# A change to a kernel

A Trainium2 kernel in raw Bass. Each change is traced through the code before it is run; then its result is given, and at the end why.

## The inputs

From the reference program:

~~~python
D_MODEL = 1024
BATCH = 1
SEQ = 1024
DEPTH = 1
HEAD_DIM = 64
N_DIFF_HEADS = 4
DIFF_V_DIM = 2 * HEAD_DIM
N_SB_HEADS = 8
DIFF_QK_WIDTH = N_DIFF_HEADS * 2 * HEAD_DIM
DIFF_V_WIDTH = N_DIFF_HEADS * DIFF_V_DIM
SB_WIDTH = N_SB_HEADS * HEAD_DIM
MIX_WIDTH = DIFF_V_WIDTH + SB_WIDTH
QKV_WIDTH = 2 * DIFF_QK_WIDTH + DIFF_V_WIDTH + 3 * SB_WIDTH
QKV_SPLITS = (DIFF_QK_WIDTH, 2 * DIFF_QK_WIDTH, 2 * DIFF_QK_WIDTH + DIFF_V_WIDTH,
              2 * DIFF_QK_WIDTH + DIFF_V_WIDTH + SB_WIDTH,
              2 * DIFF_QK_WIDTH + DIFF_V_WIDTH + 2 * SB_WIDTH)
D_FF = 2816
CONV_WIDTH = 3
N_BUCKETS = 32
MAX_DISTANCE = 128
Q_BLOCK = 128
RMS_EPS = 1e-6
N_Q_HEADS = 8
N_KV_HEADS = 2
WINDOW = 128
ATTN_BLOCK = WINDOW
ROPE_THETA = 10000.0
MLSTM_HEADS = 4
MLSTM_HEAD_DIM = 128
MLSTM_CHUNK = 64
CONV_WIDTH_2 = 4
D_FF_2 = -(-8 * D_MODEL // (3 * 256)) * 256
NORM_EPS = 1e-6
ATTN_Q_WIDTH = N_Q_HEADS * HEAD_DIM
ATTN_KV_WIDTH = N_KV_HEADS * HEAD_DIM
def setup_inputs(seed=0):
    out = dict(first_inputs(seed))
    for name, value in second_inputs(seed + 1).items():
        if name != "x":
            out[name + "_2"] = value
    return out
def setup_inputs(seed=0):
    import zlib
    import numpy as np
    out = dict(_drawn_inputs(seed))
    spreads = {}
    factors = {'lambda_q1': 3.807,
     'lambda_k1': 2.765,
     'lambda_q2': 36.486,
     'conv_b': 6.666,
     'b_ada_2': 2.702,
     'g_pre_mix_2': 3.89,
     'g_post_mix_2': 4.034,
     'conv_b_2': 64.0,
     'attn_sinks_2': 60.403,
     'mlstm_norm_w_2': 5.517,
     'g_pre_ffn_2': 3.221,
     'g_post_ffn_2': 4.134}
    for name, (base, spread) in spreads.items():
        noise = np.random.default_rng([zlib.crc32(name.encode()), seed]).standard_normal(out[name].shape)
        drawn = base * np.exp(spread * noise) if base else spread * noise
        out[name] = __import__('jax').numpy.asarray(drawn.astype(out[name].dtype))
    for name, factor in factors.items():
        out[name] = (out[name] * factor).astype(out[name].dtype)
    return out
~~~

## The kernel

This version passes the check below. Parts that the changes do not touch are left out, as marked.

~~~python
import math
from contextlib import ExitStack
from collections import namedtuple
import numpy as np
import concourse.bass as bass
from concourse import mybir
F32 = mybir.dt.float32
F32R = mybir.dt.float32r
I32 = mybir.dt.int32
ALU = mybir.AluOpType
ACT = mybir.ActivationFunctionType
AX = mybir.AxisListType.X
P = 128
S = 1024
D = 1024
HALF = 512
KT = D // P
NB = S // P
DFF = 2816
NJ = DFF // P
# ... lines 21 to 31 left out
NL, ND = NJ - 2, NJ - 3
N_QKV, N_WO, N_FFN, N_PROJ, N_GATE, N_EARLY, N_BR, N_OUT = 24, 15, 3 * NJ + 11, 23, 16, 8, 8, 16
C_QKV = 0
C_WO = C_QKV + N_QKV
C_FFN1 = C_WO + N_WO
# ... lines 37 to 41 left out
C_OUT = C_BR + N_BR
C_FFN2 = C_OUT + N_OUT
N_CHUNKS = C_FFN2 + N_FFN
RAW = 2
SL = 3
# ... lines 47 to 85 left out
def build(nc, A):
    ctx = ExitStack()
    with ctx:
        at = [-(-nc.sbuf_base // 32) * 32]
        def place(name, shape, dt=F32, offset=None):
            if offset is None:
                offset = at[0]
                at[0] += -(-4 * int(np.prod(shape[1:])) // 32) * 32
            return nc.alloc_sbuf_tensor_at(name, shape, dt, offset=offset, align_bytes=32)
        raw = place("raw", [P, RAW, 1024])
        wh = place("wh", [P, SL, 1024], F32R)
        wl = place("wl", [P, SL, 1024], F32R)
        HH_AT = at[0]
        hh = place("hh", [P, KT, S], F32R)
        hl = place("hl", [P, KT, S], F32R)
        hhf = place("hhf", [P, KT, S], F32, HH_AT)
        hlf = place("hlf", [P, KT, S], F32, HH_AT + 4 * KT * S)
        hh_read = hh[:].bitcast(F32)
        ARENA = 26 * S + 64
        ARENA_AT = at[0]
        arena = place("arena", [P, ARENA])
        ah = place("ah", [P, KT, S], F32R, ARENA_AT)
# ... lines 108 to 114 stand in the diff
        modc = place("modc", [P, 48])
        foldc = place("foldc", [P, 32])
        small = place("small", [P, P])
        dsm = place("dsm", [P, 64])
        ps = ctx.enter_context(nc.psum_tensor("ps", [P, 8 * HALF], F32))
        def T(n, k=1):
            return arena[:, n * S:(n + k) * S]
# ... lines 122 to 127 left out
        def bank(b, n=1):
            return ps[:, b * HALF:(b + n) * HALF]
# ... lines 130 to 145 left out
        gate0 gate1 b_sg b_a b_m b_s b_hi b_lo x2_in out_d
        """.split()
        Z = namedtuple("Semaphores", names)(*[ctx.enter_context(nc.semaphore(n)) for n in names])
        e_dram = nc.dram_tensor("e_scratch", (HD_DIFF, P, ONEHOT_W), F32, kind="Internal").ap()
# ... lines 150 to 155 stand in the diff
        strips = lambda t: [t[:, i * HALF:(i + 1) * HALF] for i in range(t.shape[1] // HALF)]
        NRM1 = NormBuffers(sq=strips(T(16, 2)) + strips(T(21, 2)), rstd=[bank(6), bank(7)], tmp=[[bank(4), bank(5)], strips(T(19, 2))], total=strips(T(23)))
        flat = lambda t: t.rearrange("p f t -> p (f t)")
        SPLIT_H = ([hh[:, f] for f in range(KT)], [hl[:, f] for f in range(KT)])
        SPLIT_A = ([ah[:, f] for f in range(KT)], [al[:, f] for f in range(KT)])
        JOBS, SB_JOBS = 8, 4
        Q_T, K_T = [T(0), T(2)], [T(1), T(3)]
        HV = [T(4 + r).rearrange("p (b n) -> p b n", b=NB) for r in range(2)]
        HVT = T(6)
        O1 = [T(7 + i) for i in range(JOBS)]
        S_U = [T(15), T(16), T(11)]
        S_B = [[T(17), T(18)], [T(19), T(20)]]
        S_AT = [[T(21), T(22)], [T(23), T(24)]]
# ... lines 169 to 222 left out
        def last_turn(s):
            side, lo, hi = turned(s)[-1]
# ... lines 225 to 244 left out
        GATED = [(gated[:, b, 0], gated[:, b, 1]) for b in range(2)]
        CG, CV = [T(20), T(21)], [T(22), T(23)]
# ... lines 247 to 272 left out
        def unit(group, u):
# ... lines 274 to 278 left out
        def unit_chunk(group, u, p):
            i, half = T_UNITS[u]
            c0 = (C_FFN1, C_FFN2)[group // 2]
            return (tail_at(c0) + 7 * half if group % 2 else c0 + 4 * half) + 2 * i + p
# ... lines 283 to 291 left out
        ML_SUBS = [(2 * h + c, h, c, k, max(0, (k - 4 * c) * P)) for h in range(HD_ML) for c in range(2)
# ... lines 293 to 338 left out
        B_G = [[arena[:, R4 + (2 * r + i) * S:R4 + (2 * r + i + 1) * S] for i in range(2)] for r in range(2)]
        B_T = [[arena[:, UNITS_AT + (2 * r + i) * S:UNITS_AT + (2 * r + i + 1) * S] for i in range(2)] for r in range(2)]
        def ffn_gate(c0, j):
            return c0 + 3 * j + 3
        def tail_at(c0):
# ... lines 344 to 349 stand in the diff
            def x_part(first, end, half, sem):
                sp.dma_start(X1.rearrange("p (f t) -> p f t", f=KT)[:, first:end, half_of(half)],
                             A.x.rearrange("f p t -> p f t")[:, first:end, half_of(half)]).then_inc(sem, 16)
            x_part(0, 4, 0, Z.x_in0)
            x_part(4, KT, 0, Z.x_in1)
            for c in range(RAW):
                sp.dma_start(raw[:, c], A.w[c]).then_inc((Z.raw0, Z.raw1)[c], 16)
            x_part(0, KT, 1, Z.x_in2)
            def load(c, s, n):
                sp.wait_ge(Z.split_done, n)
                sp.dma_start(raw[:, s], A.w[bass.ds(c, 1)].rearrange("a p n -> p (a n)")).then_inc(
                    (Z.raw0, Z.raw1)[s], 16)
            def weights(c):
                sp.wait_ge(Z.split_done, c - RAW + 1)
                sp.dma_start(raw[:, c % RAW], A.w[c]).then_inc((Z.raw0, Z.raw1)[c % RAW], 16)
            for c in range(RAW, 6 + RAW):
                weights(c)
            for s in range(FILL_STEPS):
                if s < 48:
                    if s == 0:
                        sp.wait_ge(Z.n_lo, 16)
                    else:
                        sp.wait_ge(Z.mod_acc, s)
                    sp.dma_start(MOD_IN, A.w_ada[s % 8, :, (s // 8) * 1024:(s // 8 + 1) * 1024]).then_inc(Z.mod_in, 16)
                for n in range(6, C_WO + SL):
# ... lines 375 to 386 stand in the diff
                pool.wait_ge((Z.raw0, Z.raw1)[r], loaded)
                pool.sem_inc(Z.pace, 1)
                pool.tensor_copy(wh[:, s], raw[:, r]).then_inc(Z.wt_hi, 1)
                pool.wait_ge(Z.wt_hi, n + 1)
                pool.tensor_tensor(wl[:, s], raw[:, r], wh[:, s].bitcast(F32), ALU.subtract).then_inc(Z.split_done, 1)
            for c in range(6):
                if c >= SL:
                    pool.wait_ge(Z.chunk_done, c - SL + 1)
                split(c % RAW, c % SL, 16 * (c // RAW + 1), c)
            def split_chunks(first, end):
                with pool.Fori(0, (end - first) // (RAW * SL)) as i:
                    for u in range(RAW * SL):
                        c = first + u
                        pool.wait_ge(Z.chunk_done, i * (RAW * SL) + (c - SL + 1))
                        split(c % RAW, c % SL, i * (16 * SL) + 16 * (c // RAW + 1), i * (RAW * SL) + c)
                for c in range(end - (end - first) % (RAW * SL), end):
                    pool.wait_ge(Z.chunk_done, c - SL + 1)
                    split(c % RAW, c % SL, 16 * (c // RAW + 1), c)
# ... lines 405 to 410 left out
            def o_split(i):
                pool.wait_ge(Z.o_norm, 2 * i + 2)
                pool.wait_ge(Z.d_w, A_N - NB - SB_N + i)
                pool.tensor_copy(hh[:, i], O1[i]).then_inc(Z.o_hi, 1)
                pool.wait_ge(Z.o_hi, i + 1)
                pool.tensor_tensor(hl[:, i], O1[i], hh_read[:, i], ALU.subtract).then_inc(Z.o_lo, 1)
            for s in range(FILL_STEPS):
# ... lines 418 to 420 left out
                for n in range(6, C_WO + SL):
                    if split_step(n) == s:
                        pool.wait_ge(Z.chunk_done, n - SL + 1)
                        split(n % RAW, n % SL, 16 * (n // RAW + 1), n)
# ... lines 425 to 431 stand in the diff
                    t = hhf[:, f, quarter(q)]
                    pool.tensor_tensor(t, Q_TMP[q][f // 2], t, ALU.add).then_inc(Z.q_px, 1)
        @block.tensor
        def _(pe):
            def product(out, slot, k, xh, xl, start, stop):
                w = slice(k * P, (k + 1) * P)
                pe.matmul(out, wh[:, slot, w], xh, start=start, stop=False)
                pe.matmul(out, wh[:, slot, w], xl, start=False, stop=False)
                return pe.matmul(out, wl[:, slot, w], xh, start=False, stop=stop)
# ... lines 441 to 491 left out
            def a_scores(s):
# ... lines 493 to 510 left out
                if i < SB_JOBS:
                    for side in range(2):
                        pe.matmul(bank(2 * side, 2)[:, w - P:w], masks[:, 0], masks[:, 1], start=False, stop=True,
                                  skip_group_check=True).then_inc(Z.z_full, 1)
            def a_turn(s, side, lo, hi):
                n = T_AT["a", s, side, lo]
                if job(s) < SB_JOBS:
                    pe.wait_ge(Z.s_a, 2 * s + side + 1)
                    src = S_B[side][s % 2]
                else:
                    pe.wait_ge(Z.d_w, s - SB_N + 1)
                    src = D_P0[s % 3]
# ... lines 523 to 567 left out
            for s in range(A_END):
# ... lines 569 to 579 left out
                for n, turn in enumerate(turning[1:]):
                    count = min(left, -(-left // (len(turning) - n)))
# ... lines 582 to 643 left out
            def last_quarters(c, gate_read, value_read):
                def down(q, f, i):
                    m = KT * q + f
                    if i == 0:
                        if m < 2:
                            pe.wait_ge(Z.t_y, 16 + T_BANK[0].index(Q_BANK[m]) + 1)
                        elif m < 4:
# ... lines 651 to 659 stand in the diff
                    last = product(bank(Q_BANK[m])[:, 0:QUARTER], (c + i) % SL, f, xh[:, quarter(q)], xl[:, quarter(q)], i == 0, i == 2)
                    if i == 2:
                        last.then_inc(Z.t_dn, 1)
                for i in range(3):
                    for f in range(4):
                        down(0, f, i)
# ... lines 666 to 677 left out
            def ffn(c0, use, x, act):
                fb = NL * use
                gate_free = (Z.g_cv, 2) if use == 0 else (Z.g_lin, 1)
                val_free = (Z.v_cv, 2) if use == 0 else (Z.f_prod, 1)
                gate_base, val_base = (0, 0) if use == 0 else (fb, fb)
                def up(j, c):
                    pe.wait_ge(Z.split_done, c + 1)
                    pe.wait_ge(gate_free[0], j * gate_free[1] + gate_base)
                    tile(slot_of[0], 0, x)
                    pe.wait_ge(Z.split_done, c + 2)
                    pe.wait_ge(val_free[0], j * val_free[1] + val_base)
                    tile(slot_of[1], 2, x)
                def down(j, b, c, slot):
                    pe.wait_ge(Z.split_done, c + 1)
                    pe.wait_ge(Z.a_lo, j + (fb + 1))
                    for o in range(16):
                        f, half = o % KT, o // KT
                        pe.wait_ge(Z.dn_free, j * 16 + (16 * ND * use + o + 1))
# ... lines 696 to 705 stand in the diff
                            pe.wait_ge(Z.n_lo, ready + k + 1)
                        last = product(bank(b), c % SL, k, x[0][k][:, half_of(half)], x[1][k][:, half_of(half)], k == 0, k == KT - 1)
# ... lines 708 to 730 left out
                pe.wait_ge(Z.split_done, c0 + 9)
                pe.wait_ge(Z.h_lo, 4 * head + 3)
                for o in range(16):
# ... lines 734 to 736 left out
                    elif o == 2:
                        gate_read(head, 2)
                    elif o == 3:
                        value_read(head, 2)
                    pe.wait_ge(Z.dn_free, 16 * ND * use + o + 1)
                    last = product(bank(4 + o % 4), (c0 + 8) % SL, f, act[0][0][:, t], act[0][1][:, t], True, True)
# ... lines 743 to 759 stand in the diff
                    for f in features:
                        if i == 0:
                            half_free(half, f)
                        last = product(bank(T_BANK[half][f]), c % SL, f, xh[:, half_of(half)], xl[:, half_of(half)], i == 0, i == 2)
# ... lines 764 to 767 left out
                def half_free(half, f):
                    b = T_BANK[half][f]
                    if half == 0 and f < 4:
                        pe.wait_ge(Z.dn_free, 16 * ND * (use + 1) + f + 1)
                    elif half == 0:
                        (gate_read, value_read)[b // 2](tail, b % 2)
                    elif f < 2:
# ... lines 775 to 777 left out
                    elif f < 4:
                        (gate_read, value_read)[f - 2](tail, 3)
                    elif f == 4:
# ... lines 781 to 789 stand in the diff
                low, high = range(4), range(4, KT)
                half_down(0, 0, range(KT))
                half_down(1, 0, low)
                half_down(2, 0, low)
# ... lines 794 to 799 stand in the diff
                gate_read(tail, 2)
                half_tile(tail, 3, 0)
# ... lines 802 to 883 left out
            def m_scores(s):
                w, h, c, k, lo = ML_SUBS[s]
# ... lines 886 to 925 left out
            def w_turn(n, g, jp):
# ... lines 927 to 934 left out
                blocks = range(4 * jp, 4 * jp + 4) if n else range(1, 8, 2)
# ... lines 936 to 970 left out
            for s in range(W_STEPS):
# ... lines 972 to 993 left out
                for i, turn in enumerate(turning[1:]):
                    count = -(-left // (len(turning) - i))
# ... lines 996 to 1021 left out
        def _(act):
# ... lines 1023 to 1092 left out
            def projected(use, y, x, split, shift, first_units):
# ... lines 1094 to 1163 left out
            def fill_out(n):
                i, kind, half = 1 + n // 6, n // 2 % 3, n % 2
                dst = (Q_T[i % 2], K_T[i % 2], HVT)[kind]
# ... lines 1167 to 1180 left out
            def turn_out(s, side, lo, hi):
                act.wait_ge(Z.t_full, T_AT["a", s, side, lo] + 1)
                dst = S_AT[side][s % 2] if job(s) < SB_JOBS else D_WT[s % 2]
# ... lines 1184 to 1189 left out
            def d_exp(s, m):
# ... lines 1191 to 1193 left out
                dst, i = D_P1[s % 2] if m else D_P0[s % 3], 2 * (s % 2) + m
# ... lines 1195 to 1277 left out
            def pace(sem, value):
                act.wait_ge(sem, value)
                act.sem_inc(Z.pace, 1)
# ... lines 1281 to 1497 left out
            def m_weights(steps):
                for s in steps:
                    w, h, c, k, lo = ML_SUBS[s]
# ... lines 1501 to 1610 left out
            def gates_load(f):
                if f >= 2:
                    act.wait_ge(Z.b_m, f - 1)
                act.dma_start(B_G[f % 2][0], sg_dram[4 + f]).then_inc((Z.gate0, Z.gate1)[f % 2], 16)
                act.dma_start(B_G[f % 2][1], sg_dram[12 + f]).then_inc((Z.gate0, Z.gate1)[f % 2], 16)
# ... lines 1616 to 1619 left out
            for f in range(KT):
                act.wait_ge((Z.gate0, Z.gate1)[f % 2], 32 * (f // 2 + 1))
                for i in range(2):
                    act.activation(B_G[f % 2][i], B_G[f % 2][i], ACT.Sigmoid).then_inc(Z.b_sg, 1)
                act.wait_ge(Z.b_s, f + 1)
                act.activation(SPLIT_A[0][f], B_T[f % 2][0], ACT.Copy).then_inc(Z.b_hi, 1)
                if f + 2 < KT:
                    gates_load(f + 2)
            act.preload_act_table_set("natural_log_exp_and_others")
# ... lines 1629 to 1656 stand in the diff
                              hhf[:, first:end, half_of(half)]).then_inc(Z.out_d, 16)
            YF2 = [hlf[:, f] for f in range(KT)]
# ... lines 1659 to 1693 left out
        def _(dve):
# ... lines 1695 to 1707 left out
                def add(f, half):
                    n, total = (KT - 1) * half + f, nrm.rstd[half]
                    dve.wait_ge(Z.n_sq, KT * half + f + 1)
                    if f > 1:
                        dve.wait_ge(Z.n_sum, n - 1)
                    dve.tensor_tensor(nrm.total[half] if f == KT - 1 else total, total, nrm.sq[f], ALU.add).then_inc(Z.n_sum, 1)
# ... lines 1714 to 1726 left out
                            add(f, 1)
            def tail_sum(use, y, half, f):
# ... lines 1729 to 1735 stand in the diff
                dve.wait_ge(Z.r_sq, KT * r + f + 1)
                if f > 1:
# ... lines 1738 to 1740 left out
            def post(use, y, x, gain, r, half, first=0, end=KT):
                t = half_of(half)
                def add(f):
                    dve.wait_ge(Z.f_y, 16 * use + KT * half + f + 1)
                    dve.tensor_tensor(x[f][:, t], post_tmp(use, f), x[f][:, t], ALU.add).then_inc(Z.f_x, 1)
# ... lines 1746 to 1748 left out
                if first == 0 and half and use < 3:
                    dve.wait_ge(Z.n_lo, 16 * (use + 1) + KT)
# ... lines 1751 to 1779 left out
            def unit_low(group, u):
                i, half, t, _, _ = unit(group, u)
                hi, lo = unit_gated(group, u)
                dve.wait_ge(Z.h_hi, 4 * group + u + 1)
                dve.tensor_tensor(lo[:, t], CV[i][:, t], hi[:, t].bitcast(F32), ALU.subtract).then_inc(Z.h_lo, 1)
            def projected(use, y, f_gain, x, n_gain, split, shift):
                r = 4 * use
                for half in range(2):
                    for f in range(1, KT):
                        running_add(r + 2 * half, half, f)
                    for f in range(KT):
                        post(use, y, x, f_gain, r + 2 * half, half, f, f + 1)
                        if f >= 2:
                            running_add(r + 2 * half + 1, half, f - 1)
                    running_add(r + 2 * half + 1, half, KT - 1)
                    norm(use + 1, x, n_gain, r + 2 * half + 1, split, shift, half)
# ... lines 1796 to 1916 left out
            def down_sums(y, j, use, c):
                dve.wait_ge(Z.dn_free, j * 16 + (16 * ND * use + 4))
                for o in range(16):
                    f, half = o % KT, o // KT
                    if o < 15:
                        dve.wait_ge(Z.dn_done, j * 15 + (15 * ND * use + o + 1))
                    else:
                        dve.wait_ge(Z.chunk_done, c + 1)
                    t = y[f][:, half * HALF:(half + 1) * HALF]
                    dve.tensor_tensor(t, bank(4 + o % 4), t, ALU.add).then_inc(Z.dn_free, 1)
# ... lines 1927 to 1935 left out
            def unit_taps(group, u, p):
# ... lines 1937 to 1939 left out
                src = bank(banks[p])
# ... lines 1941 to 2074 left out
            for n in range(N_PROJ):
# ... lines 2076 to 2109 left out
                if 14 <= n < 19:
                    i = n - 14
                    dst = T(i)
# ... lines 2113 to 2120 left out
            def m_diag(s):
                w, h, c, k, lo = ML_SUBS[s]
# ... lines 2123 to 2227 left out
            for f in range(KT):
# ... lines 2229 to 2235 left out
                dve.wait_ge(Z.b_a, f + 1)
                dve.wait_ge(Z.b_m, f + 1)
                dve.tensor_tensor(t, t, u, ALU.add).then_inc(Z.b_s, 1)
                dve.wait_ge(Z.b_hi, f + 1)
                dve.tensor_tensor(SPLIT_A[1][f], t, SPLIT_A[0][f].bitcast(F32), ALU.subtract).then_inc(Z.b_lo, 1)
            Y2t, X2t = [T(16 + f) for f in range(KT)], [hhf[:, f] for f in range(KT)]
            YF2 = [hlf[:, f] for f in range(KT)]
            dve.wait_ge(Z.x2_in, 16)
            projected(2, Y2t, lambda f: foldc[:, 16 + f:17 + f], X2t, lambda f: foldc[:, 24 + f:25 + f], SPLIT_A, 24)
            def ffn2_step(j, b, c, sums):
                sums()
                dve.wait_ge(Z.g_lin, j + (NL + 1))
                dve.wait_ge(Z.chunk_done, c + 2)
                dve.tensor_tensor(CV[b], bank(2, 2), CG[b], ALU.mult).then_inc(Z.f_prod, 1)
                dve.wait_ge(Z.a_hi, j + (NL + 1))
                dve.tensor_tensor(GATED[b][1], CV[b], GATED[b][0].bitcast(F32), ALU.subtract).then_inc(Z.a_lo, 1)
# ... lines 2252 to 2258 stand in the diff
                unit_low(2, u)
            product2(2, 3)
            down_first(YF2, 1, C_FFN2 + 8, 0, 4)
            unit_low(2, 3)
            dve.wait_ge(Z.h_lo, 12)
# ... lines 2264 to 2273 stand in the diff
                product2(3, u)
                unit_low(3, u)
            dve.wait_ge(Z.dn_free, 4 + 32 * ND)
            for f in range(KT):
                tail_sum(1, YF2, 0, f)
# ... lines 2279 to 2284 stand in the diff
            unit_low(3, 2)
            tail2_post(0, 6, KT)
# ... lines 2287 to 2305 left out
            def quarter_residual(q, f):
                dve.wait_ge(Z.f_y, Q_Y3 + KT * q + f + 1)
                t = X2t[f][:, quarter(q)]
# ... lines 2309 to 2311 left out
                if f >= 2:
                    quarter_add(f - 1)
# ... lines 2314 to 2319 stand in the diff
                    quarter_residual(0, f - 1)
                if f + 2 < KT:
# ... lines 2322 to 2339 left out
def kernel(**a):
# ... lines 2341 to 2345 left out
    part = lambda w, i: w[:, i * P:(i + 1) * P]
    qkv = chunks(np.concatenate([part(w, i) for three in ((sq, sk, sv), (dq, dk, dv)) for i in range(4) for w in three], axis=1), N_QKV)
    w_o = chunks(np.concatenate([a["w_o"][0][512:], a["w_o"][0][:512]], axis=0), KT)
    up = chunks(a["w_up"][0], 2 * NJ)
# ... lines 2350 to 2402 left out
~~~

## The check

Each version is built for the chip and then run in the instruction-level simulator with its race detector on. The run must end, and the outputs must be finite and agree with the reference within bounds. A version can fail by a data race, a semaphore race, a deadlock, NaN or inf, wrong values, a read of memory that it has not written, or a refusal by the build. The simulator fills memory that was never written with NaN and refuses most reads of bytes that still belong to an earlier tile.

## Change 1, to the kernel above

~~~diff
--- before.py
+++ after.py
@@ -108,7 +108,9 @@
         al = place("al", [P, KT, S], F32R, ARENA_AT + 4 * KT * S)
         gated = place("gated", [P, 2, 2, S], F32R, ARENA_AT + 4 * 16 * S)
         gated2 = place("gated2", [P, 2, S], F32R, ARENA_AT + 4 * 24 * S)
+        MASKS_AT = at[0]
         masks = place("masks", [P, 4, P], F32R)
+        weight_sum = place("weight_sum", [P, HALF], F32, MASKS_AT)
         cols = place("cols", [P, N_COLS])
         mats = place("mats", [P, N_KEPT])
         wsm = place("wsm", [P, 80])
@@ -150,6 +152,9 @@
         x2_dram = nc.dram_tensor("x2_scratch", (P, KT * S), F32, kind="Internal").ap()
         m_dram = nc.dram_tensor("m_scratch", (HD_ML, S), F32, kind="Internal").ap()
         sg_dram = nc.dram_tensor("gate_scratch", (20, P, S), F32, kind="Internal").ap()
+        Reused = namedtuple("Reused", "x_sum x_hi x_lo copied c_sum x2_out0 x2_out1 a21_out a21_in x2_in0 x2_in1")
+        R = Reused(x_sum=Z.b_a, x_hi=Z.b_hi, x_lo=Z.b_lo, copied=Z.b_sg, c_sum=Z.b_s, x2_out0=Z.x_in0, x2_out1=Z.x_in1,
+                   a21_out=Z.x_in2, a21_in=Z.mask_in, x2_in0=Z.x2_in, x2_in1=Z.tab)
         block = ctx.enter_context(nc.Block())
         X1 = T(8, 8)
         Y1 = T(0, 8)
@@ -344,6 +349,34 @@
             return c0 + 3 * NL + 3
         def half_of(half):
             return slice(half * HALF, (half + 1) * HALF)
+        ST_FIRST = 4
+        ST_N = NL - ST_FIRST
+        ST_UNITS, ST_BLOCKS = 9, 7
+        C_ST = ffn_gate(C_FFN2, ST_FIRST)
+        ST_DONE = NL + ST_FIRST
+        ST_LAST = ST_DONE + 2 * ST_N
+        def counted(c):
+            return c + (ST_UNITS - 3) * ST_N if c >= tail_at(C_FFN2) else c
+        def st_unit(n, i):
+            return n * ST_UNITS + (C_ST + i + 1)
+        def st_slot(n, i):
+            h = (2 * (C_ST % SL) + ST_UNITS * n + i) % (2 * SL)
+            return h // 2, h % 2
+        LO, HI = slice(0, HALF), slice(HALF, S)
+        S_F32 = [[hhf[:, i, LO] for i in range(4)], [hhf[:, i, HI] for i in range(4)],
+                 [hhf[:, 4 + i, LO] for i in range(4)], [hhf[:, 4 + i, HI] for i in range(4)]]
+        S_LOW = [[hh[:, i, LO] for i in range(4)], [hh[:, i, HI] for i in range(4)],
+                 [hh[:, 4 + i, LO] for i in range(4)], [hh[:, 4 + i, HI] for i in range(4)]]
+        S_HIGH = [[al[:, i, HI] for i in range(4)], [ah[:, i, HI] for i in range(4)],
+                  [gated2[:, i // 2, half_of(i % 2)] for i in range(4)], [gated[:, 0, i // 2, half_of(i % 2)] for i in range(4)]]
+        S_AT_HI = {2: 0, 1: 1, 0: 2, 3: 3}
+        A_BLOCK = {(r, q): [(ah[:, 4 * q + i, half_of(r)], al[:, 4 * q + i, half_of(r)]) for i in range(4)]
+                   for r, q in ((0, 0), (0, 1), (1, 0), (1, 1))}
+        S_BLOCK = [[(S_HIGH[m][i], S_LOW[m][i]) for i in range(4)] for m in range(4)]
+        ST_GATE, ST_SUM, ST_SUM7, ST_COPY = T(20), T(22)[:, LO], T(22)[:, HI], T(23)[:, LO]
+        A21_DRAM = [sg_dram[0:4, :, half_of(i)].rearrange("f p t -> p f t") for i in range(2)]
+        A21 = [a[:, 0:4, HI].bitcast(F32) for a in (ah, al)]
+        x2_half = lambda half: (x2_dram.rearrange("p (f t) -> p f t", f=KT)[:, :, half_of(half)], hhf[:, :, half_of(half)])
         BY_HALF = [(f, half) for half in range(2) for f in range(KT)]
         @block.sync
         def _(sp):
@@ -375,12 +408,37 @@
                     if split_step(n) == s:
                         weights(n + RAW)
             first = C_WO + SL + RAW
-            loops = (N_CHUNKS - first) // RAW
+            loops = (C_ST + 2 - first) // RAW
             with sp.Fori(0, loops) as i:
                 for s in range(RAW):
                     load(i * RAW + (first + s), (first + s) % RAW, i * RAW + (first + s - 1))
-            for c in range(first + loops * RAW, N_CHUNKS):
+            for c in range(first + loops * RAW, C_ST + 2):
                 weights(c)
+            sp.wait_ge(Z.split_done, st_unit(0, 5))
+            sp.dma_start(raw[:, C_ST % RAW], A.w[C_ST + 2]).then_inc((Z.raw0, Z.raw1)[C_ST % RAW], 16)
+            def st_load(n, u):
+                c, r = n * 3 + C_ST, (C_ST + 3 * u) % RAW
+                load(c, r, n * ST_UNITS + (st_unit(0, 6) - ST_UNITS))
+                load(c + 1, 1 - r, n * ST_UNITS + (st_unit(0, 8) - ST_UNITS))
+                load(c + 2, r, n * ST_UNITS + st_unit(0, 5))
+            with sp.Fori(0, (ST_N - 2) // 2) as i:
+                for u in range(2):
+                    st_load(i * 2 + (1 + u), 1 + u)
+            last = ST_N - 1
+            for c in range(3 * last, 3 * last + 3):
+                sp.wait_ge(Z.split_done, (st_unit(last - 1, 6), st_unit(last - 1, 8), st_unit(last, 5))[c - 3 * last])
+                sp.dma_start(raw[:, (C_ST + c) % RAW], A.w[C_ST + c]).then_inc((Z.raw0, Z.raw1)[(C_ST + c) % RAW], 16)
+            for c in range(tail_at(C_FFN2), N_CHUNKS):
+                n = c - tail_at(C_FFN2)
+                sp.wait_ge(Z.split_done, (st_unit(last, 6), st_unit(last, 8))[n] if n < RAW else counted(c) - RAW + 1)
+                sp.dma_start(raw[:, c % RAW], A.w[c]).then_inc((Z.raw0, Z.raw1)[c % RAW], 16)
+                if n == 0:
+                    sp.wait_ge(Z.chunk_done, st_unit(last, 6))
+                    for i in range(2):
+                        sp.dma_start(A21[i], A21_DRAM[i]).then_inc(R.a21_in, 16)
+                elif n in (2, 3):
+                    dram, x2 = x2_half(n - 2)
+                    sp.dma_start(x2, dram).then_inc((R.x2_in0, R.x2_in1)[n - 2], 16)
         @block.gpsimd
         def _(pool):
             def split(r, s, loaded, n):
@@ -425,7 +483,101 @@
             pool.wait_ge(Z.chunk_done, N_QKV)
             for i in range(JOBS - 1):
                 o_split(i)
-            split_chunks(C_WO + SL, N_CHUNKS)
+            def split_chunk(c):
+                pool.wait_ge(Z.chunk_done, counted(c) - SL + 1)
+                split(c % RAW, c % SL, 16 * (c // RAW + 1), c)
+            def x_sums(phase):
+                for i in range(4):
+                    n = 4 * phase + i
+                    (s1, s2, s3, s4), strip = [t[i] for t in S_F32], S_F32
+                    a = [[(t[i][0].bitcast(F32), t[i][1].bitcast(F32)) for t in (A_BLOCK[r, 0], A_BLOCK[r, 1])] for r in range(2)]
+                    dst, p, q, op = ((s1, *a[1][1], ALU.add), (s3, *a[1][0], ALU.add), (s1, s1, s3, ALU.add), (s2, *a[0][0], ALU.add),
+                                     (s3, s2, s3, ALU.subtract), (s2, s1, s2, ALU.subtract), (s4, *a[0][1], ALU.add),
+                                     (s4, s4, s2, ALU.subtract))[phase]
+                    if n == 0:
+                        pool.wait_ge(Z.n_lo, 64)
+                        pool.wait_ge(R.x2_out0, 32)
+                    if phase == 3 and i == 0:
+                        pool.wait_ge(R.x2_out1, 32)
+                    if phase in (2, 4, 5, 7):
+                        pool.wait_ge(R.x_sum, KT + n - 3)
+                    pool.tensor_tensor(dst, p, q, op).then_inc(R.x_sum, 1)
+            def x_low(m):
+                for i in range(4):
+                    n = KT + 4 * S_AT_HI[m] + i
+                    pool.wait_ge(R.x_hi, n + 1)
+                    pool.tensor_tensor(S_LOW[m][i], S_F32[m][i], S_HIGH[m][i].bitcast(F32), ALU.subtract).then_inc(R.x_lo, 1)
+            split_chunks(C_WO + SL, C_FFN2 + 10)
+            for c, phases in ((10, (0, 1, 2)), (11, (3, 4)), (12, ()), (13, (5, 6)), (14, (7,))):
+                for phase in phases:
+                    x_sums(phase)
+                split_chunk(C_FFN2 + c)
+            x_low(2)
+            def st_split(n, u, between=None):
+                g, v = (C_ST + 3 * u) % RAW, (C_ST + 3 * u + 1) % RAW
+                loads = lambda k: n * 3 + (C_ST + k)
+                raws = (Z.raw0, Z.raw1)
+                b11, b21, b12, b22 = raw[:, g, LO], raw[:, g, HI], raw[:, v, LO], raw[:, v, HI]
+                ops, units = n * 13 + C_ST, n * ST_UNITS + C_ST
+                def part(i, src, hi_count, first_use=None):
+                    slot, at_half = st_slot(u, i)
+                    w = slice(at_half * HALF, (at_half + 1) * HALF)
+                    if isinstance(n, int) and n == 0 and i < 6:
+                        pool.wait_ge(Z.chunk_done, C_ST - 2 + i // 2)
+                    else:
+                        pool.wait_ge(Z.chunk_done, units + (i - 5))
+                    pool.sem_inc(Z.pace, 1)
+                    pool.tensor_copy(wh[:, slot, w], src).then_inc(Z.wt_hi, 1)
+                    pool.wait_ge(Z.wt_hi, ops + hi_count)
+                    pool.tensor_tensor(wl[:, slot, w], src, wh[:, slot, w].bitcast(F32), ALU.subtract).then_inc(Z.split_done, 1)
+                def weight_add(dst, p, q, splits, count):
+                    pool.wait_ge(Z.split_done, units + splits)
+                    pool.wait_ge(Z.wt_hi, ops + count)
+                    pool.tensor_tensor(dst, p, q, ALU.subtract).then_inc(Z.wt_hi, 1)
+                def arrived(k):
+                    r, c = (C_ST + 3 * u + k) % RAW, C_ST + 3 * u + k
+                    if isinstance(n, int):
+                        pool.wait_ge(raws[r], 16 * ((C_ST + 3 * n + k) // RAW + 1))
+                    else:
+                        pool.wait_ge(raws[r], (n - u) * 24 + 16 * (c // RAW + 1))
+                arrived(0)
+                part(0, b11, 1)
+                arrived(1)
+                weight_add(b11, b12, b11, 1, 1)
+                weight_add(b12, b22, b12, 1, 2)
+                pool.wait_ge(Z.wt_hi, ops + 3)
+                part(1, b12, 4)
+                weight_add(weight_sum[:], b22, b11, 2, 4)
+                if between:
+                    between(1)
+                pool.wait_ge(Z.wt_hi, ops + 5)
+                part(2, weight_sum[:], 6)
+                part(3, b21, 7)
+                if between:
+                    between(0)
+                weight_add(b21, b21, weight_sum[:], 4, 7)
+                part(4, b11, 9)
+                part(5, b21, 10)
+                if between:
+                    between(3)
+                part(6, b22, 11)
+                arrived(2)
+                part(7, raw[:, g, LO], 12)
+                part(8, raw[:, g, HI], 13)
+            st_split(0, 0, x_low)
+            st_split(1, 1)
+            with pool.Fori(0, (ST_N - 2) // 2) as i:
+                for u in range(2):
+                    st_split(i * 2 + (2 + u), u)
+            for c in range(tail_at(C_FFN2), N_CHUNKS):
+                n = (c - tail_at(C_FFN2)) + 13 * ST_N + C_ST
+                pool.wait_ge(Z.chunk_done, counted(c) - SL + 1)
+                pool.wait_ge((Z.raw0, Z.raw1)[c % RAW], 16 * (c // RAW + 1))
+                pool.sem_inc(Z.pace, 1)
+                pool.tensor_copy(wh[:, c % SL], raw[:, c % RAW]).then_inc(Z.wt_hi, 1)
+                pool.wait_ge(Z.wt_hi, n + 1)
+                pool.tensor_tensor(wl[:, c % SL], raw[:, c % RAW], wh[:, c % SL].bitcast(F32), ALU.subtract).then_inc(Z.split_done, 1)
+            pool.wait_ge(R.x2_in1, 64)
             for q in range(2):
                 for f in range(1, KT, 2):
                     pool.wait_ge(Z.f_y, Q_Y3 + KT * q + f + 1)
@@ -651,9 +803,9 @@
                             (gate_read, value_read)[m - 2](3, 3)
                         else:
                             pe.wait_ge(Z.t_y, Q_Y + m - 3)
-                    pe.wait_ge(Z.split_done, c + i + 1)
+                    pe.wait_ge(Z.split_done, counted(c + i) + 1)
                     if i == 0:
-                        pe.wait_ge(Z.a_lo, 2 * NL)
+                        pe.wait_ge(Z.a_lo, ST_LAST)
                     else:
                         pe.wait_ge(Z.h_lo, 14 + i)
                     xh, xl = T_DOWN[i]
@@ -696,10 +848,51 @@
                         t = slice(half * HALF, (half + 1) * HALF)
                         last = product(bank(4 + o % 4), slot, f, act[b][0][:, t], act[b][1][:, t], True, True)
                         last.then_inc(Z.dn_done if o < 15 else Z.chunk_done, 1)
+                def st_up(n, u):
+                    def block_product(i, b, blocks, start):
+                        slot, at_half = st_slot(u, i)
+                        pe.wait_ge(Z.split_done, st_unit(n, i))
+                        for k in range(4):
+                            w = slice(at_half * HALF + k * P, at_half * HALF + (k + 1) * P)
+                            xh, xl = blocks[k]
+                            pe.matmul(bank(b), wh[:, slot, w], xh, start=start and k == 0, stop=False, skip_group_check=True)
+                            pe.matmul(bank(b), wh[:, slot, w], xl, start=False, stop=False, skip_group_check=True)
+                            last = pe.matmul(bank(b), wl[:, slot, w], xh, start=False, stop=(k == 3), skip_group_check=True)
+                        last.then_inc(Z.chunk_done, 1)
+                    def sums_ready(m):
+                        if isinstance(n, int) and n == 0:
+                            pe.wait_ge(R.x_lo, KT + 4 * S_AT_HI[m] + 4)
+                    pe.wait_ge(Z.g_lin, n * 2 + ST_DONE)
+                    block_product(0, 0, A_BLOCK[0, 0], True)
+                    pe.wait_ge(Z.f_prod, n * 2 + ST_DONE)
+                    sums_ready(2)
+                    block_product(1, 3, S_BLOCK[2], True)
+                    pe.wait_ge(Z.a_lo, n * 2 + ST_DONE)
+                    sums_ready(1)
+                    block_product(2, 1, S_BLOCK[1], True)
+                    pe.wait_ge(R.copied, n + (2 * KT + 1))
+                    block_product(3, 0, A_BLOCK[0, 1], False)
+                    sums_ready(0)
+                    block_product(4, 2, S_BLOCK[0], True)
+                    pe.wait_ge(R.c_sum, n * 5 + (KT + 2))
+                    block_product(5, 3, A_BLOCK[1, 1], False)
+                    sums_ready(3)
+                    pe.wait_ge(R.c_sum, n * 5 + (KT + 3))
+                    block_product(6, 2, S_BLOCK[3], False)
+                def st_down(n, u):
+                    for o in range(16):
+                        f, half = o % KT, o // KT
+                        if o in (0, 4):
+                            pe.wait_ge(Z.split_done, st_unit(n, ST_BLOCKS + o // 4))
+                        pe.wait_ge(Z.dn_free, n * 16 + (16 * (ST_FIRST - 1) + 16 * ND + o + 1))
+                        slot, at_half = st_slot(u, ST_BLOCKS + f // 4)
+                        last = product(bank(4 + o % 4), slot, 4 * at_half + f % 4, GATED[1][0][:, half_of(half)],
+                                       GATED[1][1][:, half_of(half)], True, True)
+                        last.then_inc(Z.chunk_done if o in (11, 15) else Z.dn_done, 1)
                 head, tail, r0 = 2 * use, 2 * use + 1, 8 * use
                 def half_tile(group, u, p, mean=None, ready=None):
                     c = unit_chunk(group, u, p)
-                    pe.wait_ge(Z.split_done, c + 1)
+                    pe.wait_ge(Z.split_done, counted(c) + 1)
                     half, b = T_UNITS[u][1], U_BANKS[group][u][p]
                     for k in range(KT):
                         if ready is not None:
@@ -743,17 +936,30 @@
                     last.then_inc(Z.dn_done if o < 15 else Z.chunk_done, 1)
                 slot_of = [c0 % SL, (c0 + 1) % SL]
                 down_slot = (c0 + 2) % SL
-                with pe.Fori(0, (NL - 2) // 2) as i:
-                    for u in range(2):
-                        c = i * 6 + ffn_gate(c0, 2 + u)
-                        up(i * 2 + (2 + u), c)
-                        down(i * 2 + (1 + u), 1 - u, c + 2, down_slot)
+                if use == 0:
+                    with pe.Fori(0, (NL - 2) // 2) as i:
+                        for u in range(2):
+                            c = i * 6 + ffn_gate(c0, 2 + u)
+                            up(i * 2 + (2 + u), c)
+                            down(i * 2 + (1 + u), 1 - u, c + 2, down_slot)
+                else:
+                    for j in range(2, ST_FIRST):
+                        up(j, ffn_gate(c0, j))
+                        down(j - 1, (j - 1) % 2, ffn_gate(c0, j) + 2, down_slot)
+                    st_up(0, 0)
+                    st_down(0, 0)
+                    st_up(1, 1)
+                    st_down(1, 1)
+                    with pe.Fori(0, (ST_N - 2) // 2) as i:
+                        for u in range(2):
+                            st_up(i * 2 + (2 + u), u)
+                            st_down(i * 2 + (2 + u), u)
                 ct = tail_at(c0)
                 def half_down(i, half, features):
                     c = ct + 7 * half + 4 + i
-                    pe.wait_ge(Z.split_done, c + 1)
+                    pe.wait_ge(Z.split_done, counted(c) + 1)
                     if i == 0:
-                        pe.wait_ge(Z.a_lo, NL * (use + 1))
+                        pe.wait_ge(Z.a_lo, ST_LAST if use else NL)
                     else:
                         pe.wait_ge(Z.h_lo, 4 * tail + 2 * half + i)
                     xh, xl = T_DOWN[i]
@@ -781,9 +987,15 @@
                         pe.wait_ge(Z.f_y, 16 * (1 + 2 * use) + KT)
                     else:
                         pe.wait_ge(Z.t_y, 16 * use + KT + f - 4)
-                pe.wait_ge(gate_free[0], NL * gate_free[1] + gate_base)
+                if use:
+                    pe.wait_ge(Z.g_lin, ST_LAST)
+                else:
+                    pe.wait_ge(gate_free[0], NL * gate_free[1])
                 half_tile(tail, 0, 0)
-                pe.wait_ge(val_free[0], NL * val_free[1] + val_base)
+                if use:
+                    pe.wait_ge(Z.a_lo, ST_LAST)
+                else:
+                    pe.wait_ge(val_free[0], NL * val_free[1])
                 half_tile(tail, 0, 1)
                 half_tile(tail, 1, 0)
                 half_tile(tail, 1, 1)
@@ -794,6 +1006,8 @@
                 half_down(1, 0, high)
                 half_down(2, 0, high)
                 pe.wait_ge(Z.t_y, 16 * use + 3)
+                if use:
+                    pe.wait_ge(R.a21_in, 48)
                 half_tile(tail, 2, 0, (3, r0 + 4, 0))
                 pe.wait_ge(Z.t_y, 16 * use + 4)
                 half_tile(tail, 2, 1)
@@ -1629,28 +1843,67 @@
             act.wait_ge(Z.chunk_done, C_OUT)
             act.dma_start(hhf[:].rearrange("p f t -> p (f t)"), x2_dram).then_inc(Z.x2_in, 16)
             Y2t, X2t = [T(16 + f) for f in range(KT)], [hhf[:, f] for f in range(KT)]
-            projected(2, Y2t, X2t, SPLIT_A, 24, lambda n: None)
+            def x2_store(half, sem):
+                dram, x2 = x2_half(half)
+                act.dma_start(dram, x2).then_inc(sem, 16)
+            projected(2, Y2t, X2t, SPLIT_A, 24, lambda n: x2_store(0, R.x2_out0) if n == 0 else None)
+            x2_store(1, R.x2_out1)
             def gate2(group, u):
                 i, half, t, b, _ = unit(group, u)
-                act.wait_ge(Z.chunk_done, unit_chunk(group, u, 0) + 1)
+                act.wait_ge(Z.chunk_done, counted(unit_chunk(group, u, 0)) + 1)
                 if group == 3 and half == 0:
-                    act.wait_ge(Z.f_prod, 2 * NL - 1 + i)
+                    act.wait_ge(Z.f_prod, ST_LAST)
                 act.activation(CG[i][:, t], bank(b), ACT.Silu).then_inc(Z.h_gl, 1)
             for u in range(4):
                 gate2(2, u)
                 unit_high(2, u)
+                if u == 2:
+                    act.wait_ge(Z.n_lo, 64)
+                    for i in range(2):
+                        act.dma_start(A21_DRAM[i], A21[i]).then_inc(R.a21_out, 16)
             act.wait_ge(Z.h_hi, 12)
             act.sem_inc(Z.g_lin, 2)
             act.sem_inc(Z.a_hi, 2)
-            def ffn2_step(j, b, c):
-                pace(Z.chunk_done, c + 1)
-                pace(Z.f_prod, j + (NL - 1))
-                act.activation(CG[b], bank(0, 2), ACT.Silu).then_inc(Z.g_lin, 1)
-                pace(Z.f_prod, j + (NL + 1))
-                act.activation(GATED[b][0], CV[b], ACT.Copy).then_inc(Z.a_hi, 1)
-            with act.Fori(0, (NL - 2) // 2) as i:
-                for u in range(2):
-                    ffn2_step(i * 2 + (2 + u), u, i * 6 + ffn_gate(C_FFN2, 2 + u))
+            def silu2(j):
+                act.wait_ge(Z.chunk_done, ffn_gate(C_FFN2, j) + 1)
+                act.wait_ge(Z.f_prod, j + (NL - 1))
+                act.activation(CG[j % 2], bank(0, 2), ACT.Silu).then_inc(Z.g_lin, 1)
+            def high2(j):
+                act.wait_ge(Z.f_prod, j + (NL + 1))
+                act.activation(GATED[j % 2][0], CV[j % 2], ACT.Copy).then_inc(Z.a_hi, 1)
+            def x_high(m):
+                for i in range(4):
+                    act.wait_ge(R.x_sum, KT + (12, 24, 20, 32)[m] - 3 + i)
+                    act.activation(S_HIGH[m][i], S_F32[m][i], ACT.Copy).then_inc(R.x_hi, 1)
+            silu2(2)
+            high2(2)
+            x_high(2)
+            silu2(3)
+            act.wait_ge(Z.chunk_done, ffn_gate(C_FFN2, 3) + 2)
+            act.wait_ge(R.a21_out, 48)
+            x_high(1)
+            x_high(0)
+            act.wait_ge(Z.chunk_done, C_ST)
+            x_high(3)
+            high2(3)
+            def st_step(n):
+                pace(Z.chunk_done, st_unit(n, 0))
+                pace(Z.a_lo, n * 2 + ST_DONE)
+                pace(R.c_sum, n * 5 + KT)
+                act.activation(ST_COPY, bank(0), ACT.Copy).then_inc(R.copied, 1)
+                pace(Z.chunk_done, st_unit(n, 3))
+                pace(Z.f_prod, n * 2 + ST_DONE)
+                act.activation(ST_GATE[:, LO], bank(0), ACT.Silu).then_inc(Z.g_lin, 1)
+                pace(R.c_sum, n * 5 + (KT + 4))
+                act.activation(ST_GATE[:, HI], bank(3), ACT.Silu).then_inc(Z.g_lin, 1)
+                pace(Z.f_prod, n * 2 + (ST_DONE + 1))
+                pace(Z.dn_done, n * 14 + (15 * (ND + ST_FIRST - 1) + 8))
+                act.activation(GATED[1][0][:, LO], bank(2), ACT.Copy).then_inc(Z.a_hi, 1)
+                pace(Z.f_prod, n * 2 + (ST_DONE + 2))
+                pace(Z.chunk_done, st_unit(n, 8))
+                act.activation(GATED[1][0][:, HI], bank(1), ACT.Copy).then_inc(Z.a_hi, 1)
+            with act.Fori(0, ST_N) as i:
+                st_step(i)
             def store(half, first, end):
                 act.wait_ge(Z.f_x, 48 + KT * half + end)
                 act.dma_start(A.out.rearrange("f p t -> p f t")[:, first:end, half_of(half)],
@@ -1729,7 +1982,7 @@
                 if f < KT - 1:
                     dve.wait_ge(Z.t_dn, (KT - 1) * (2 * use + half) + f + 1)
                 else:
-                    dve.wait_ge(Z.chunk_done, tail_at((C_FFN1, C_FFN2)[use]) + 7 + 7 * half)
+                    dve.wait_ge(Z.chunk_done, counted(tail_at((C_FFN1, C_FFN2)[use]) + 6 + 7 * half) + 1)
                 t = y[f][:, half_of(half)]
                 dve.tensor_tensor(t, bank(T_BANK[half][f]), t, ALU.add).then_inc(Z.t_y, 1)
             def running_add(r, half, f):
@@ -2252,7 +2505,7 @@
             def product2(group, u):
                 i, half, t, _, b = unit(group, u)
                 dve.wait_ge(Z.h_gl, 4 * group + u + 1)
-                dve.wait_ge(Z.chunk_done, unit_chunk(group, u, 1) + 1)
+                dve.wait_ge(Z.chunk_done, counted(unit_chunk(group, u, 1)) + 1)
                 dve.tensor_tensor(CV[i][:, t], bank(b), CG[i][:, t], ALU.mult).then_inc(Z.h_prod, 1)
             for u in range(3):
                 product2(2, u)
@@ -2264,10 +2517,41 @@
             dve.sem_inc(Z.f_prod, 2)
             dve.sem_inc(Z.a_lo, 2)
             down_first(YF2, 1, C_FFN2 + 8, 4, 16)
-            with dve.Fori(0, (NL - 2) // 2) as i:
-                for u in range(2):
-                    c = i * 6 + ffn_gate(C_FFN2, 2 + u)
-                    ffn2_step(i * 2 + (2 + u), u, c, lambda: down_sums(YF2, i * 2 + (1 + u), 1, c + 2))
+            for j in range(2, ST_FIRST):
+                c = ffn_gate(C_FFN2, j)
+                ffn2_step(j, j % 2, c, lambda: down_sums(YF2, j - 1, 1, c + 2))
+            def st_step(n):
+                def add(dst, p, q, unit, sums):
+                    dve.wait_ge(Z.chunk_done, st_unit(n, unit))
+                    if sums:
+                        dve.wait_ge(R.c_sum, n * 5 + (KT + sums))
+                    dve.tensor_tensor(dst, p, q, ALU.add).then_inc(R.c_sum, 1)
+                dve.wait_ge(R.copied, n + (2 * KT + 1))
+                add(ST_SUM, bank(1), ST_COPY, 2, 0)
+                add(ST_SUM7, bank(3), ST_SUM, 2, 1)
+                add(bank(1), bank(2), ST_SUM7, 4, 2)
+                add(bank(3), bank(3), ST_SUM, 5, 0)
+                add(bank(2), bank(2), ST_SUM, 6, 3)
+                dve.wait_ge(R.c_sum, n * 5 + (KT + 5))
+                dve.wait_ge(Z.g_lin, n * 2 + (ST_DONE + 1))
+                dve.tensor_tensor(bank(2), bank(2), ST_GATE[:, LO], ALU.mult).then_inc(Z.f_prod, 1)
+                dve.wait_ge(Z.g_lin, n * 2 + (ST_DONE + 2))
+                dve.tensor_tensor(bank(1), bank(1), ST_GATE[:, HI], ALU.mult).then_inc(Z.f_prod, 1)
+                dve.wait_ge(Z.dn_free, n * 16 + (16 * (ND + ST_FIRST - 1) + 4))
+                for o in range(16):
+                    f, half = o % KT, o // KT
+                    if o in (11, 15):
+                        dve.wait_ge(Z.chunk_done, st_unit(n, ST_BLOCKS + o // 15))
+                    else:
+                        dve.wait_ge(Z.dn_done, n * 14 + (15 * (ND + ST_FIRST - 1) + o + (1 if o < 11 else 0)))
+                    t = YF2[f][:, half_of(half)]
+                    dve.tensor_tensor(t, bank(4 + o % 4), t, ALU.add).then_inc(Z.dn_free, 1)
+                for half, b in ((0, 2), (1, 1)):
+                    hi, lo = GATED[1]
+                    dve.wait_ge(Z.a_hi, n * 2 + (ST_DONE + half + 1))
+                    dve.tensor_tensor(lo[:, half_of(half)], bank(b), hi[:, half_of(half)].bitcast(F32), ALU.subtract).then_inc(Z.a_lo, 1)
+            with dve.Fori(0, ST_N) as i:
+                st_step(i)
             def tail2_post(half, first, end):
                 post(3, YF2, X2t, lambda f: modc[:, 40 + f:41 + f], 12 + half, half, first, end)
             for u in range(2):
@@ -2279,6 +2563,7 @@
                 if f >= 2:
                     running_add(12, 0, f - 1)
             running_add(12, 0, KT - 1)
+            dve.wait_ge(R.x2_in0, 32)
             tail2_post(0, 0, 4)
             product2(3, 2)
             tail2_post(0, 4, 6)
@@ -2314,6 +2599,7 @@
             quarter_add(KT - 1)
             quarter_sum(1, 0)
             quarter_sum(1, 1)
+            dve.wait_ge(R.x2_in1, 64)
             for f in range(KT):
                 quarter_scale(0, f)
                 if f % 2:
~~~

### Trace

1. The hunks in order.
 - `weight_sum` is placed over `masks` (512 words each).
 - `Reused` renames eleven semaphores.
 - Constants set a seven-product scheme for steps 4 to 19 of the second FFN; `counted` shifts tail counts.
 - Sync: loads per step, A21 reload, x2 reload.
 - Pool: `x_sums`, `x_low`, `st_split`, tail splits.
 - Tensor: `st_up`, `st_down` on banks 0-3 and 4-7, tail waits.
 - Scalar: x2 and A21 stores, `x_high`, `st_step`.
 - Vector: `st_step`, tail waits on `x2_in0` and `x2_in1`.

2. Constants. NL=20, ND=19, C_FFN2=39+77+71=187, C_ST=202, tail_at=250, ST_N=16, ST_DONE=24, ST_LAST=56. 202+3·16=250. Sixteen steps make 144 units, so chunk_done stands at 346 before the tail, and `counted(250)`=250+96=346.

3. Is the algebra right? `x_sums` gives s1=A21+A22, s3=A11-A21, s2=s1-A11, s4=A12-s2. Pool forms T1=b12-b11, T3=b22-b12, T2=b22-T1, T4=b21-T2. Bank 0 gets A11·b11 and, after the copy, A12·b21: gate, first half. Bank 1 becomes P5+(P7+P1+P6): value, second half. Bank 3 becomes P7+P4+(P1+P6): gate, second half. Bank 2 becomes P5+P3+(P1+P6): value, first half. The silu and multiply halves match. The identities hold.

4. Does each unit hold the operand its product wants? Splits go b11, T3, T2, b21, T1, T4, b22; products take A11, S3, S2, A12, S1, A22, S4. All seven match.

5. Pool counts. wt_hi per step: copy 1, T1 2, T3 3, copy 4, T2 5, copies 6 and 7, T4 8, copies 9 to 13. Each `hi_count` equals its position, and T4 at 8 precedes the wait for 9 before the copy of b21. Over 16 steps 208 are added; the tail uses `13 * ST_N + C_ST`. Closed.

6. Weight slots. n=0: units 0,1 in slot 1 (chunk 199, wait 200), 2,3 in slot 2 (chunk 200, wait 201), 4,5 in slot 0 (chunk 201, wait 202). Unit 6 reuses unit 0 and waits 203. The tail starts at h=146%6=2, slot 1, equal to 250%3; chunk 252 waits 346, all units. Closed.

7. Raw buffers. Chunk 204 overwrites raw0 after split_done 208, when b11 and b21 are finished; chunk 205 goes to raw1 after unit 6, the last read of b22; chunk 206 to raw0 after unit 8. n=15: 247 raw1, 248 raw0, 249 raw1; 250 into raw0 after unit 6, 251 into raw1 after unit 8. `(n - u) * 24` is three chunks on two buffers at 16 each. For 252 the wait is 347, the split of 250.

8. Does accumulation in PSUM survive? `start=True` occurs once per bank per step (banks 0, 3, 1, 2). The Trainium skill's PSUM page says such a matmul clears bits in its own bank only and that Vector and Scalar writes leave them alone. Products 3, 5 and 6 therefore add to P1, P7 and P5. Vector overwrites banks 1, 2 and 3 only after their last accumulation.

9. Bank conflicts. Product 3 waits for `copied`. Product 5 waits for c_sum KT+2, after bank 3 was read. Product 6 waits for KT+3, after bank 2 was read. The silu of bank 3 waits KT+4. Scalar copies bank 2 after f_prod+1 while Vector works on bank 1, and copies bank 1 after f_prod+2; the subtracts wait for a_hi. In the next step product 0 waits for g_lin, product 2 for both a_lo; product 4 on bank 2 follows that. Each Vector op has one PSUM tensor input, as the PSUM page requires.

10. Down counts. Per step 14 dn_done and two chunk_done at o=11 and 15. Base 15·22. For o=12 the twelfth dn_done is expected: base+12. Scalar waits base+8, the first half read, before overwriting GATED[1] LO, and unit 8 before HI. dn_free: j=3+n gives 16(22+n)+o+1. Total downs 3+16=19, so the later 4+32·ND still holds.

11. SBUF lifetimes. ST_COPY lies on CV[1], overwritten after a_lo 24; ST_GATE on CG[0], after f_prod 24; ST_SUM on CV[0], whose Scalar reader is covered by a_hi 23. gated[:,0] is filled after chunk_done 202, when down(2) has finished. al and ah HI are overwritten after chunk_done 201, a21_out 48 and, for ah, phase 5. The al overwrite follows it in Scalar order.

12. `x_sums` over hhf: could it overwrite X2 early? n_lo 64 covers all normalisation reads; x2_out0 covers LO writes, x2_out1 the HI writes from phase 3. Phase waits KT+n-3 cover the operation four back. `x_low(1)` overwrites s2 after phase 7, and Pool's `wt_hi` waits in between cover that read. The hook position in `projected` is left out, so the point of x2_store(0) is not printed.

13. Deadlock at the seam? Scalar: high2(2) needs f_prod 23, which needs chunk 198; pool splits 198 after phases 3 and 4, which wait only on stores and norms. x_high(3) needs phase 7, before chunk 201's split. PE product 2 needs a_lo 24, hence high2(3), hence chunk_done 202 and x_high(3); none needs a new product. Pool's `x_low(3)` needs the same. No cycle. In step n Vector's products need g_lin and Vector's own adds before them, and Scalar's dn_done wait needs Vector's sums, which follow those products.

14. Tail. A21 returns after chunk_done st_unit(15,6), when every product has read S_HIGH; half_tile(tail,2,0) waits 48. X2 halves return later on the same queue, and Vector and pool wait 32 and 64. The new bases of mask_in and tab are set by lines left out; 16 and 48 would fit. The PE tail waits g_lin 56 and then a_lo 56. Whether a later reader uses `masks` is also in lines left out; the printed readers belong to attention.

15. Weighing. Every printed count, slot, bank and lifetime agrees. The riskiest new access is product 6 into bank 2 beside Vector's read, closed by `R.c_sum` KT+3. What remains is in unprinted bases and mask use. The forecast is a pass.

Verdict before the run: it passes the check (chance of passing: 80 in 100).

### Result

The version passed the check. It also gave the right result on a Trainium2 chip.

## Why change 1 passed

A near version failed with a data race:

~~~text
RaceCondition: Single-core race (core 0)
WRITE(raw_49) without proper synchronization with prior op WRITE(raw_49) which is Pool instruction #542, but this WRITE is only synchronized with Pool instructions through #541. The current op is SDMA packets on HWDGE queue of SP (qSPDynamicHW) engines 0,1,2,3,4,5,6,7,8,9,10,11,12,13,14,15 (#263 on engine 0).
Prior Instruction I-961 :  PL TensorTensor wait:S[wt_hi]>=211 out=[dt.float32@raw_49_set:[[2048, 128], [1, 512]]] in=[dt.float32@raw_49_set+1024:[[2048, 128], [1, 512]], dt.float32@raw_49_set:[[2048, 128], [1, 512]]] op=AluOpType.subtract  update:S[wt_hi]++1
[cut]
~~~

From that version to this one:

~~~diff
--- before.py
+++ after.py
@@ -409,5 +409,5 @@
                         weights(n + RAW)
             first = C_WO + SL + RAW
-            loops = (N_CHUNKS - first) // RAW
+            loops = (C_ST + 2 - first) // RAW
             with sp.Fori(0, loops) as i:
                 for s in range(RAW):
@@ -1889,4 +1889,5 @@
             def st_step(n):
                 pace(Z.chunk_done, st_unit(n, 0))
+                pace(Z.a_lo, n * 2 + ST_DONE)
                 pace(R.c_sum, n * 5 + KT)
                 act.activation(ST_COPY, bank(0), ACT.Copy).then_inc(R.copied, 1)
~~~

The riskiest place is raw reuse. Pool now changes raw after its first split: `weight_add(b11, b12, b11, 1, 1)` writes it. So chunk `C_ST + 2` may land only after `sp.wait_ge(Z.split_done, st_unit(0, 5))`. The old loads wait only for `split_done >= c - 1`. `loops = (C_ST + 2 - first) // RAW` ends the old loads in time.

The near version ran that loop toward `N_CHUNKS`. Its message names a Pool subtract from raw offsets 1024 and 0 into 0 at `wt_hi>=211`. That is the first `weight_add`, count 1, so `C_ST` is 210. Chunk 212 went to raw 0 once `split_done` reached 211, which part 0 supplies: Pool #541 is covered, #542 is not. The passing wait is 216. The rule, that a DMA must wait for another engine's last compute write to its destination, comes from the message.

The added `pace(Z.a_lo, n * 2 + ST_DONE)` orders Scalar's write of `ST_COPY`, which lies on `CV[1]`, after Vector's low-part read. Without it no printed wait of Scalar covers that read on the first trip. That fault alone: not run.

The seven products recombine exactly, which the pass supports.

The trace in hindsight. Step 7 decided it with the raw waits, but never tested where the old load loop ends. Step 2 is false: "39+77+71=187" summed over left-out lines; the message gives `C_ST` 210, so `C_FFN2` is 195, the tail starts at 258 and `counted` gives 354. Step 6 is false: "units 0,1 in slot 1"; they use slot 0, and the tail starts in slot 0. Step 7's "Chunk 204 overwrites raw0 after split_done 208" is chunk 212 after 216. The other chunk numbers and split counts of steps 6 and 7, and the chunk numbers of steps 11 and 13, are also 8 too low. The relations between waits survive. Step 11 states the `a_lo` 24 order correctly without quoting its line. Steps 12 and 14 left the hook position, semaphore bases and `masks` readers open; the pass settles those for the simulator.

To carry over. When a consumer starts modifying a DMA landing buffer in place, check both the new load's wait and that the old load loop stops before the first chunk that lands on a modified buffer.
